# A change to a kernel

A Trainium2 kernel in raw Bass. Each change is traced through the code before it is run; then its result is given, and at the end why.

## The inputs

From the reference program:

~~~python
D_MODEL = 1024
BATCH = 1
SEQ = 256
DEPTH = 2
D_MIX = D_MODEL
C_CONV = D_MIX // 4
NSA_HEADS = 4
HEAD_DIM = 64
C_NSA = NSA_HEADS * HEAD_DIM
C_SGU = D_MIX // 4
C_POOL = D_MIX // 4
CONV_K = 31
CMP_LEN = 32
CMP_STRIDE = 16
SEL_LEN = 64
SEL_TOPK = 16
WINDOW = 512
Q_BLOCK = 128
SGU_CHUNK = 128
SGU_GROUPS = 4
POOL_WINDOWS = (2, 4, 8, 16)
FFN_DIM = 2816
FFN_CONV_K = 3
ROPE_THETA = 10000.0
RMS_EPS = 1e-6
LN_EPS = 1e-5
NEG_INF = -1e30
FORCE_SCORE = 1e6
N_IN = 2 * C_CONV + C_NSA + 6 * HEAD_DIM + 3 * NSA_HEADS + 2 * C_SGU + C_POOL
DEPTH_2 = 1
GRID_W = 64
CTX_LEN = 256
MIX_WIDTH = D_MODEL
FOURIER_HEAD_DIM = 64
FOURIER_WIDTH = MIX_WIDTH // 4
FOURIER_HEADS = FOURIER_WIDTH // FOURIER_HEAD_DIM
SSD_WIDTH = MIX_WIDTH - FOURIER_WIDTH
SSD_HEAD_DIM = 64
SSD_HEADS = SSD_WIDTH // SSD_HEAD_DIM
SSD_GROUPS = 4
SSD_STATE = 128
GROUP_STATE = SSD_GROUPS * SSD_STATE
CONV_WIDTH = 3
CHUNK = 128
D_FF = 2816
N_MOD = 9
MACARON_WEIGHT = 0.5
EPS = 1e-6
def setup_inputs(seed=0):
    out = dict(first_inputs(seed))
    for name, value in second_inputs(seed + 1).items():
        if name != "x":
            out[name + "_2"] = value
    return out
def setup_inputs(seed=0):
    import zlib
    import numpy as np
    out = dict(_drawn_inputs(seed))
    spreads = {}
    factors = {'conv_ln_b': 5.433,
     'nsa_pe_k': 8.0,
     'sgu_ln_g': 3.207,
     'sgu_ln_b': 7.948,
     'ctx_2': 41.056,
     'ada_b_2': 3.747,
     'ffn1_norm_pre_2': 3.212,
     'ffn1_norm_post_2': 3.855,
     'conv_b_2': 8.0,
     'd_skip_2': 184.833,
     'ffn2_norm_pre_2': 3.46,
     'ffn2_norm_post_2': 4.361,
     'nsa_pe_v': 2.799,
     'c_ctx_2': 5.181,
     'ssd_norm_2': 2.809}
    for name, (base, spread) in spreads.items():
        noise = np.random.default_rng([zlib.crc32(name.encode()), seed]).standard_normal(out[name].shape)
        drawn = base * np.exp(spread * noise) if base else spread * noise
        out[name] = jnp.asarray(drawn.astype(out[name].dtype))
    for name, factor in factors.items():
        out[name] = (out[name] * factor).astype(out[name].dtype)
    return out
~~~

## The kernel

This version passes the check below. Parts that the changes do not touch are left out, as marked.

~~~python
from contextlib import ExitStack
import numpy as np
import concourse.bass as bass
from concourse import mybir
from concourse.alu_op_type import AluOpType as ALU
ACT = mybir.ActivationFunctionType
F32 = mybir.dt.float32
F32R = mybir.dt.float32r
AX_X = mybir.AxisListType.X
P = 128
T = 256
D = 1024
KD = D // P
FF = 2816
FB = FF // P
LAYERS = 2
RING = 3
CHUNK = 2048
DVE_PART = 1280
PAD = 30
N_CMP = 15
HEADS1 = 4
W1_COLS = 1932
GATE_COL = 1152
SGU_COL = 1164
POOL_COL = 1676
MIX1_CHUNKS = 8
OUT_CHUNKS = 4
UP_CHUNKS = FB
DOWN_CHUNKS = FB // 2
LAYER_CHUNKS = MIX1_CHUNKS + OUT_CHUNKS + UP_CHUNKS + DOWN_CHUNKS
# ... lines 32 to 38 stand in the diff
CTX_PROJ_CHUNKS = 6
MIX2_COLS = 2840
V_NORM = 0
V_SSDN, V_ADAB, V_ROWS = 48, 54, 126
V_CW, V_CB, V_ROWS2 = 0, 42, 56
R_MIX_PRE, R_MIX_POST, R_FFN_PRE, R_FFN_POST = 0, 8, 16, 24
R_DW, R_DWB, R_CLG, R_CLB, R_PSC, R_SGB, R_ROWS = 32, 94, 96, 98, 100, 102, 106
def tables():
    i = np.arange(P)
    blk = lambda m: np.kron(np.eye(2), m)
    cols = {}
    cols["ident"] = np.eye(P)
    cols["ones"] = np.ones((P, P))
    row, col = i[:, None], i[None, :]
# ... lines 53 to 118 left out
    def __init__(self, sem, per=1):
        self.sem, self.per = sem, per
    def after(self, call, steps=None):
        return call * self.per + (self.per if steps is None else steps)
class Place:
    def __init__(self, fixed, turns=0):
        self.fixed, self.turns = fixed, turns
    def at(self, steps, turns=0):
        return Place(self.fixed + steps, self.turns + turns)
    @property
    def slot(self):
        return self.fixed % RING
    @property
    def reused(self):
        return self.fixed >= RING or not isinstance(self.turns, int) or self.turns > 0
    def count(self, steps=0):
        return self.turns * RING + (self.fixed + steps)
    def landed(self):
        return self.turns * 32 + 32 * (self.fixed // RING + 1)
class Steps:
    def __init__(self, eng, sem):
        self.eng, self.sem, self.base, self.n = eng, sem, 0, 0
# ... lines 141 to 151 left out
def build(nc, names, ins, out, at, at1, at2):
    a = dict(zip(names, ins))
    ctx = ExitStack()
    with ctx:
        def sb(name, shape, dt=F32):
            return ctx.enter_context(nc.sbuf_tensor(name, shape, dt))
        def sem(name):
            return ctx.enter_context(nc.semaphore(name))
# ... lines 160 to 162 left out
        K = {k: tab[:, o:o + w] for k, (o, w) in at.items()}
# ... lines 164 to 169 left out
        work = sb("work", [P, KD, T])
# ... lines 171 to 173 left out
        vcol = sb("vcol", [P, R_ROWS])
        fcol = sb("fcol", [P, 2, 88])
        csil = sb("csil", [P, 2, KD])
        mod = sb("mod", [P, ADA_BLOCKS, 2])
        before = nc.sbuf_bytes_remaining
        with ExitStack() as one_ctx:
            def one_(name, shape, dt=F32):
                return one_ctx.enter_context(nc.sbuf_tensor(name, shape, dt))
            vrow = one_("vrow", [R_ROWS, P])
            perow = one_("perow", [32, P])
            pecol = one_("pecol", [P, 32])
            frow = one_("frow", [88, 2, P])
# ... lines 186 to 206 left out
            K.update({k: tab1[:, o:o + w] for k, (o, w) in at1.items()})
# ... lines 208 to 210 left out
        cT = sb("cT", [P, KD, T])
        h0 = cT[:].rearrange("p k t -> p (k t)")[:, 0:GROUPS * 2 * GW].rearrange("p (g d c) -> p g d c", g=GROUPS, d=2)
        xrow = sb("xrow", [P, 2, P])
        xcol = sb("xcol", [P, 2, P])
# ... lines 215 to 223 left out
        with ExitStack() as turn_ctx:
            def tmp(name, shape, dt=F32):
                return turn_ctx.enter_context(nc.sbuf_tensor(name, shape, dt))
# ... lines 227 to 244 left out
            outt = pT[:].rearrange("p b h k -> p (b h k)")[:, 0:2 * D].rearrange("p (t d) -> p t d", t=2)
# ... lines 246 to 250 left out
        with ExitStack() as turn_ctx:
            def tmp(name, shape, dt=F32):
                return turn_ctx.enter_context(nc.sbuf_tensor(name, shape, dt))
# ... lines 254 to 257 left out
        with ExitStack() as turn_ctx:
            def tmp(name, shape, dt=F32):
                return turn_ctx.enter_context(nc.sbuf_tensor(name, shape, dt))
# ... lines 261 to 279 left out
        ada = [sb(f"ada{i}", [P, KD, P]) for i in range(RING)]
        lin = ctx.enter_context(nc.psum_tensor("lin", [P, RING, 512], F32))
        acc = ctx.enter_context(nc.psum_tensor("acc", [P, 4, 512], F32))
        misc = ctx.enter_context(nc.psum_tensor("misc", [P, 512], F32))
# ... lines 284 to 300 left out
        e_xc = event("input_copied", 4)
        e_vt = event("vectors_turned", 1)
        e_vc = event("vectors_copied", 1)
# ... lines 304 to 333 left out
        (t_vt, t_vc, t_gn, d_tr, d_x, d_e, d_a, d_dt, d_cs, d_cc, c_w, c_xt, c_bt, c_bc, c_xw, c_h, c_hc, f_p, f_pc, f_f,
# ... lines 335 to 401 left out
        def split_high(act, n, width=CHUNK):
            act.wait_ge(s_raw[n.slot], n.landed())
            if n.reused:
                act.wait_ge(s_used, n.count(1 - RING))
            nc.scalar.activation(whi[n.slot][:, 0:width], raw[n.slot][:, 0:width], ACT.Copy).then_inc(s_hi, 1)
        def split_low(eng, n, width=CHUNK):
# ... lines 408 to 413 left out
        def by_threes(eng, n_steps, body, steps=None, per=0):
# ... lines 415 to 426 left out
        def base(layer):
            return Place(STREAM0, 0).at(0, layer * (LAYER_CHUNKS // RING))
        STREAM0 = 0
        TOTAL = STREAM0 + LAYERS * LAYER_CHUNKS
# ... lines 431 to 451 left out
        def load_mixer_vectors(eng, layer):
            rows = lambda n: one(a[n], layer).rearrange("(r p) -> r p", p=P)
            for r0, name, k in ((R_MIX_PRE, "norm_mix_pre", 8), (R_MIX_POST, "norm_mix_post", 8),
# ... lines 455 to 457 left out
                eng.dma_start(vrow[r0:r0 + k, :], rows(name)).then_inc(s_par, 16)
            eng.dma_start(vrow[R_DW:R_DW + 62, :], one(a["conv_dw_w"], layer).rearrange("k (b p) -> (k b) p", p=P)).then_inc(s_par, 16)
            eng.dma_start(vrow[R_SGB:R_SGB + 4, :], one(a["sgu_b"], layer)).then_inc(s_par, 16)
            eng.dma_start(perow[:, 0:64], one(a["nsa_pe_k"], layer)).then_inc(s_par, 16)
            eng.dma_start(perow[:, 64:128], one(a["nsa_pe_v"], layer)).then_inc(s_par, 16)
# ... lines 463 to 481 left out
        def load_ffn_params(eng, layer):
            rows = one(a["ffn_conv_w"], layer).rearrange("k (b p) -> k b p", p=P)
            eng.dma_start(frow[0:44, 0, :], rows[0]).then_inc(s_fpar, 16)
            eng.dma_start(frow[44:88, 0, :], rows[1]).then_inc(s_fpar, 16)
            eng.dma_start(frow[0:44, 1, :], rows[2]).then_inc(s_fpar, 16)
            eng.dma_start(frow[44:88, 1, :], one(a["ffn_conv_b"], layer).rearrange("(b p) -> b p", p=P)).then_inc(s_fpar, 16)
# ... lines 488 to 490 left out
        def sum_step(k):
            return mm(misc[:, 0:T], K["ones"], work[:, k, :], start=(k == 0), stop=(k == KD - 1), skip_group_check=True)
        def root_act(act, c):
            act.wait_ge(e_ss.sem, e_ss.after(c))
            nc.scalar.activation(root[:], misc[:, 0:T], ACT.Sqrt, bias=K["eps6"], scale=1.0 / D).then_inc(e_rt.sem, 1)
# ... lines 496 to 498 left out
        def pre_pe(pe, c):
            for k in range(KD):
                pe.wait_ge(e_sq.sem, e_sq.after(c, k + 1))
                i = sum_step(k)
            i.then_inc(e_ss.sem, 1)
        def pre_act(act, c, x, x_ready, shift=None, between=None):
            for k in range(KD):
                x_ready(act, k)
                nc.scalar.activation(work[:, k, :], x[:, k, :], ACT.Square).then_inc(e_sq.sem, 1)
            if between:
                between()
            root_act(act, PRE(c))
            for k in range(KD):
                act.wait_ge(e_nv.sem, e_nv.after(c, k + 1))
                if shift:
                    i = nc.scalar.activation(hhi[:, k, :], work[:, k, :], ACT.Identity, bias=shift(k))
                else:
                    i = nc.scalar.activation(hhi[:, k, :], work[:, k, :], ACT.Copy)
                i.then_inc(e_nh.sem, 1)
        def pre_dve(dve, st, c, x, gain, shift=None):
            rstd_dve(dve, st, PRE(c))
            for k in range(KD + 1):
# ... lines 521 to 526 left out
                if shift:
                    i = dve.scalar_tensor_tensor(out=hlo[:, k - 1, :], in0=work[:, k - 1, :], scalar=shift(k - 1),
# ... lines 529 to 563 left out
        def x_updated(eng, c, k=KD - 1):
            eng.wait_ge(e_xe.sem, e_xe.after(c, k // 2 + 1))
            if k > 0:
                eng.wait_ge(e_xo.sem, e_xo.after(c, (k + 1) // 2))
        def after_post(c):
            return lambda eng, k: x_updated(eng, c, k)
# ... lines 570 to 599 left out
        def ffn_pe(pe, f, n0, post, more=lambda down, j, turn: None, before_sums=lambda: None):
            def up(j, turn):
# ... lines 602 to 608 left out
                for s in range(2):
                    for k in range(KD):
                        if static and j == 0 and s == 0:
                            pe.wait_ge(e_h.sem, e_h.after(PRE_OF(f), k + 1))
                        i = mm3(lin[:, n.slot, s * T:(s + 1) * T], [t[:, s, k, :] for t in w], hhi[:, k, :],
# ... lines 614 to 629 left out
        def ffn1_act(act, f, n0, width=lambda k: CHUNK):
# ... lines 631 to 633 left out
            def high(i, slot):
                act.wait_ge(e_pr.sem, f * FB + i + 1)
                nc.scalar.activation(ahi[:, bass.ds(i, 1), :].squeeze(1), prod[:, slot, :], ACT.Copy).then_inc(e_ah.sem, 1)
            def step(j, turn):
# ... lines 638 to 643 left out
                split_high(act, n0.at(j + 2, turn))
# ... lines 645 to 648 left out
                for s in range(2):
                    b = i + s * FB
                    nc.scalar.activation(taps[:, j, s, :], lin[:, slot, s * T:(s + 1) * T], ACT.Identity,
                                         bias=fcol[:, 1, bass.ds(b + 44, 1)], scale=fcol[:, 1, bass.ds(b, 1)])\
                        .then_inc(e_c0.sem, 1) if s else \
                        nc.scalar.activation(taps[:, j, s, :], lin[:, slot, s * T:(s + 1) * T], ACT.Identity,
                                             bias=fcol[:, 1, bass.ds(b + 44, 1)], scale=fcol[:, 1, bass.ds(b, 1)])
# ... lines 656 to 659 left out
        def ffn1_dve(dve, st, f, n0):
            def step(j, turn):
# ... lines 662 to 665 left out
                for tap in (1, 0):
                    d = 2 - tap
                    for s in range(2):
                        ins = dve.scalar_tensor_tensor(
                            out=taps[:, j, s, d:T], in0=lin[:, slot, s * T:(s + 1) * T - d],
                            scalar=fcol[:, 0, bass.ds(i + (s * FB + 44 * tap), 1)], in1=taps[:, j, s, d:T],
# ... lines 672 to 696 left out
        def ffn2_act(act, f, n0):
            def high(i, slot):
                act.wait_ge(e_cv.sem, f * FB + i + 1)
                nc.scalar.activation(ahi[:, bass.ds(i, 1), :].squeeze(1), prod[:, slot, :], ACT.Copy).then_inc(e_ah.sem, 1)
            def step(j, turn):
                i = turn * RING + j
                split_high(act, n0.at(j + 2, turn))
# ... lines 704 to 708 left out
                nc.scalar.activation(gel[:, j, :], lin[:, n0.at(j).slot, 0:T], ACT.Silu).then_inc(e_sg.sem, 1)
            by_threes(act, UP_CHUNKS, step)
            high(FB - 1, (FB - 1) % RING)
        def ffn2_dve(dve, f, n0):
            def step(j, turn):
                split_low(dve, n0.at(j + 2, turn))
                dve.wait_ge(e_sg.sem, (f - LAYERS) * FB + turn * RING + (j + 1))
                dve.tensor_tensor(prod[:, j, :], gel[:, j, :], lin[:, n0.at(j).slot, T:2 * T], ALU.mult).then_inc(e_cv.sem, 1)
# ... lines 717 to 722 left out
            def step(j, turn):
                i = turn * RING + j
                split_low(pool, n0.at(j + 2, turn))
                if not (isinstance(turn, int) and turn == 0 and j == 0):
                    low(i - 1, (j - 1) % RING)
            by_threes(pool, UP_CHUNKS, step)
            low(FB - 1, (FB - 1) % RING)
        def down_split(eng, n0, split, after=2, first_steps=None):
            def step(j, turn):
                static = isinstance(turn, int)
                if not (static and RING * turn + j + 2 >= DOWN_CHUNKS + after):
                    split(eng, n0.at(UP_CHUNKS + j + 2, turn))
                if first_steps and static and turn == 0:
# ... lines 736 to 752 stand in the diff
            rows_pe(pe, n, lambda h: hhi[:, 2 * pair + h, :], lambda h: hlo[:, 2 * pair + h, :], first, 2 * L if last else None,
                    lambda h: None)
        def heads(h):
            return slice(64 * (h % 2), 64 * (h % 2) + 64), h // 2
        ROUNDS = ((0, 0, "acc", 0), (1, 0, "acc", 1), (0, 1, "acc", 2), (1, 1, "acc", 2))
        def round_scores(r):
            branch, tb, where, b = ROUNDS[r]
            keys = (tb + 1) * P
            t = acc if where == "acc" else lin
            if tb == 0:
# ... lines 763 to 781 stand in the diff
                n = n0.at(j)
                width, offs = (140, (0, 12)) if j == 2 else (256, (0, P))
                cols_pe(pe, n, lin[:, n.slot, :], 2,
                        (lambda k: pe.wait_ge(e_h.sem, e_h.after(2 * L, k + 1))) if j == 0 else None, width, offs)
            def scores(r):
                branch, tb, _, _ = ROUNDS[r]
                s = round_scores(r)
                for h in (0, 2, 1, 3):
                    ps, hp = heads(h)
                    i = mm(s[:, h, :], qrot[ps, hp, tb * P:(tb + 1) * P], krot[ps, branch, 0:(tb + 1) * P])
                    if h == 2:
                        st(i)
                i.then_inc(m_sc.sem, 1)
            blk = 0
            def turn(r):
# ... lines 797 to 799 left out
                for kb in range(tb + 1):
                    if blk >= 2:
                        pe.wait_ge(m_pc.sem, m_pc.after(L, blk - 1))
                    for h in range(HEADS1):
                        i = pe.transpose(acc[:, blk % 2, h * P:(h + 1) * P], prob[:, h, kb * P:(kb + 1) * P], K["ident"])
# ... lines 805 to 809 left out
            for j in range(2):
                mm(acc[:, 0, j * T:(j + 1) * T], K["rope_turn"], qT[:, j, :])
            for b in range(2):
                mm(acc[:, 1, b * T:(b + 1) * T], K["twice"][0:64, :], kvT[0:64, 1 + b, :])
                i = mm(acc[:, 2, b * T:(b + 1) * T], K["twice_turn"][0:64, :], kvT[0:64, 1 + b, :])
            i.then_inc(m_rope.sem, 1)
            for b in range(3):
                for t in range(2):
                    o = (2 * b + t) * P
                    dst = acc[:, 3, o:o + P] if b < 2 else misc[:, t * P:(t + 1) * P]
                    i = pe.transpose(dst, kvT[:, 1 + b, t * P:(t + 1) * P], K["ident"])
# ... lines 821 to 856 left out
            for t in range(2):
                for b in range(2):
                    i = pe.transpose(lin[:, 2, t * T + b * P:t * T + (b + 1) * P], vT[:, b, t * P:(t + 1) * P], K["ident"])
            i.then_inc(m_vx.sem, 1)
            for g in range(4):
                i = pe.transpose(lin[:, 0, g * P:(g + 1) * P], wsp[:, g, :], K["ident"])
# ... lines 863 to 865 left out
            for t in range(2):
                pe.wait_ge(m_pc.sem, m_pc.after(L, 5 + t))
                for h in range(HEADS1):
                    i = pe.transpose(acc[0:N_CMP, t, h * P:(h + 1) * P], probc[:, t * 4 + h, 0:N_CMP], K["ident"])
# ... lines 870 to 890 left out
            for b in range(2):
                i = mm(lin[:, 0, b * T:(b + 1) * T], pw[:, b, :], pooled[:, b, :])
            i.then_inc(m_pm.sem, 1)
            pe.wait_ge(m_cy.sem, m_cy.after(L))
            for b in range(2):
                i = mm(misc[:, 0:T], K["ones"], convy[:, b, :], start=(b == 0), stop=(b == 1))
# ... lines 897 to 899 left out
            for p in range(OUT_CHUNKS):
                cat_pe(pe, L, n0.at(MIX1_CHUNKS + p), p, p == 0, p == OUT_CHUNKS - 1)
                if p == 0:
                    pe.wait_ge(m_cq.sem, m_cq.after(L))
                    for b in range(2):
                        i = mm(misc[:, T:2 * T], K["ones"], sig[:, b, :], start=(b == 0), stop=(b == 1))
# ... lines 906 to 911 left out
        def mixer1_act(act, st, L, n0):
            def split(j):
                split_high(act, n0.at(j + 2), 1120 if j + 2 == 2 else CHUNK)
            def take(j):
                act.wait_ge(s_used, n0.count(j + 1))
                src = lin[:, n0.at(j).slot, :].rearrange("p (b t) -> p b t", b=2)
                dst, fn = ((qT[:], ACT.Copy), (kvT[:, 0:2, :], ACT.Copy), (kvT[:, 2:4, :], ACT.Copy), (aT[:], ACT.Copy),
                           (sig[:], ACT.Sigmoid), (uT[:], ACT.Gelu_apprx_tanh), (vT[:], ACT.Gelu_apprx_tanh),
                           (zpad[:, :, 16:16 + T], ACT.Copy))[j]
                nc.scalar.activation(dst, src, fn).then_inc(m_ev.sem, 1)
            blk = 0
            def copies(count):
                nonlocal blk
                for _ in range(count):
                    act.wait_ge(m_pt.sem, m_pt.after(L, blk + 1))
                    nc.scalar.activation(pT[:, blk, :, :], acc[:, blk % 2, :].rearrange("p (h k) -> p h k", h=4),
                                         ACT.Copy).then_inc(m_pc.sem, 1)
# ... lines 929 to 943 left out
            nc.scalar.activation(vtok[:], acc[:, 3, :].rearrange("p (b c) -> p b c", b=4)[:, :, 64:128], ACT.Copy)
# ... lines 945 to 954 left out
            nc.scalar.activation(kc[:, 0:N_CMP], misc[:, 272:272 + N_CMP], ACT.Copy)
            nc.scalar.activation(vc[:], misc[0:N_CMP, 288:352], ACT.Copy).then_inc(m_kcc.sem, 1)
# ... lines 957 to 968 left out
            split_high(act, n0.at(MIX1_CHUNKS + 2))
            copies(2)
            act.wait_ge(m_bn.sem, m_bn.after(L))
            nc.scalar.activation(srt[:, 0:2], mv[:, :, 1], ACT.Sqrt, bias=K["eps5"]).then_inc(m_br.sem, 1)
            for t in range(2):
                act.wait_ge(m_pt.sem, m_pt.after(L, 7 + t))
                nc.scalar.activation(pcT[0:N_CMP, 4 * t:4 * t + 4, :], acc[0:N_CMP, t, :].rearrange("p (h k) -> p h k", h=4),
                                     ACT.Copy).then_inc(m_pc.sem, 1)
            act.wait_ge(m_pm.sem, m_pm.after(L))
            for b in range(2):
                i = nc.scalar.activation(work[:, 6 + b, :], lin[:, 0, b * T:(b + 1) * T], ACT.Copy,
                                         scale=vcol[:, R_PSC + b:R_PSC + b + 1])
            i.then_inc(m_cpool.sem, 1)
            for pos in range(3):
# ... lines 983 to 985 left out
                nc.scalar.activation(hhi[:, 2 * p:2 * p + 2, :], work[:, 2 * p:2 * p + 2, :], ACT.Copy).then_inc(m_cah.sem, 1)
            act.wait_ge(m_cc.sem, m_cc.after(L))
            nc.scalar.activation(sig[:], convy[:], ACT.Square).then_inc(m_cq.sem, 1)
            split_high(act, n0.at(MIX1_CHUNKS + 3))
            act.wait_ge(m_cs.sem, m_cs.after(L, 2))
            nc.scalar.activation(croot[:], misc[:, T:2 * T], ACT.Sqrt, bias=K["eps5"], scale=1.0 / T).then_inc(m_cr.sem, 1)
            act.wait_ge(m_cn.sem, m_cn.after(L))
            for b in range(2):
                i = nc.scalar.activation(work[:, b, :], convy[:, b, :], ACT.Silu, bias=vcol[:, R_CLB + b:R_CLB + b + 1],
                                         scale=vcol[:, R_CLG + b:R_CLG + b + 1])
            st(i)
            nc.scalar.activation(hhi[:, 0:2, :], work[:, 0:2, :], ACT.Copy).then_inc(m_cah.sem, 1)
            for j in (4, 5):
                split_high(act, n0.at(MIX1_CHUNKS + j))
        m_cpool = event("pool_scaled", 1)
        def mixer1_dve(dve, st, L, n0):
# ... lines 1002 to 1007 left out
            for half in range(2):
                i = dve.tensor_tensor(cbuf[:, 16 * half:16 * half + 16, :], src[:, :, half:half + N_CMP],
                                      pecol[:, 16 * half:16 * half + 16].unsqueeze(2).broadcast_to([P, 16, N_CMP]), ALU.add)
# ... lines 1011 to 1014 left out
            cos = K["cos"].unsqueeze(1).broadcast_to([P, 2, T])
            sin = K["sin"].unsqueeze(1).broadcast_to([P, 2, T])
# ... lines 1017 to 1027 left out
            def conv(t0, t1):
                for k in range(t0, t1):
                    for b in range(2):
                        w = vcol[:, R_DW + 2 * k + b:R_DW + 2 * k + b + 1]
                        if k == 0:
                            i = dve.tensor_scalar(convy[:, b, :], glu[:, b, 0:T], w, vcol[:, R_DWB + b:R_DWB + b + 1],
# ... lines 1034 to 1043 left out
            def highest(r):
# ... lines 1045 to 1050 left out
                bar = K["bar_le"].unsqueeze(1).broadcast_to([P, 4, P])
# ... lines 1052 to 1075 left out
            bar = K["cmp_bar"].rearrange("p (t k) -> p t k", t=2)[:, :, 0:N_CMP]
# ... lines 1077 to 1095 left out
            seen = K["cmp_seen"].rearrange("p (t k) -> p t k", t=2)[:, :, 0:N_CMP]
# ... lines 1097 to 1105 left out
            for t in range(2):
                i = dve.bn_stats(bns[:, t, :], lin[:, 2, t * T:(t + 1) * T])
# ... lines 1108 to 1112 left out
            dve.tensor_tensor(wspT[:], lin[:, 0, :].rearrange("p (g t) -> p g t", g=4),
                              K["col_ge"].unsqueeze(1).broadcast_to([P, 4, P]), ALU.mult).then_inc(m_ws.sem, 1)
# ... lines 1115 to 1117 left out
            for t in range(2):
                i = dve.tensor_scalar(vn[:, t, :], lin[:, 2, t * T:(t + 1) * T], mv[:, t, 0:1], srt[:, 2 + t:3 + t],
# ... lines 1120 to 1144 left out
        def mixer1_pool(pool, st, L, n0):
# ... lines 1146 to 1151 left out
            for b in range(2):
# ... lines 1153 to 1157 left out
                for h in range(2):
                    q = slice(64 * h, 64 * h + 64)
                    i = pool.tensor_tensor(pooled[q, b, :], psum2[q, 2 * b + h, 16:W],
                                           K["inv_count"][q, b * T:(b + 1) * T], ALU.mult)
# ... lines 1162 to 1177 left out
        def ada_load(sp, L, down, j, turn):
            for t, slot in ada_blocks(down, j, turn):
                if L or down or not (isinstance(turn, int) and turn == 0):
                    sp.wait_ge(e_ad.sem, L * ADA_LAYER + t + (1 - RING))
                sp.dma_start(ada[slot][:], a["ada_w_2"][0].rearrange("(k p) c -> p k c", p=P)
                             [:, :, bass.ds(t * P + L * ADA_LAYER * P, P)]).then_inc(s_ada[slot], 16)
        def ada_pe(pe, L, down, j, turn):
            for t, slot in ada_blocks(down, j, turn):
# ... lines 1186 to 1188 left out
                for k in range(KD):
                    i = mm(misc[:, bass.ds(2 * t + T, 2)], ada[slot][:, k, :], csil[:, :, k], start=(k == 0), stop=(k == KD - 1))
                i.then_inc(e_ad.sem, 1)
        N_P2 = 18 * 16
        def load_second_params(eng, part):
            rows = lambda name: a[name].rearrange("o (r p) -> (o r) p", p=P)
            go = lambda dst, src: eng.dma_start(dst, src).then_inc(s_p2, 16)
            if part == 0:
                for j, name in enumerate(("ffn1_norm_pre_2", "ffn1_norm_post_2", "mix_norm_pre_2", "mix_norm_post_2",
                                          "ffn2_norm_pre_2", "ffn2_norm_post_2")):
                    go(xrow[8 * j:8 * j + 8, 0, :], rows(name))
            elif part == 1:
                go(tab2[:], a["tables_2"])
                go(xrow[V_SSDN:V_SSDN + 6, 0, :], rows("ssd_norm_2"))
                go(xrow[V_ADAB:V_ADAB + ADA_BLOCKS, 0, :], rows("ada_b_2"))
                go(xrow[V_CW:V_CW + 3 * CONV_BLOCKS, 1, :], a["conv_w_2"][0].rearrange("k (b p) -> (k b) p", p=P))
                go(xrow[V_CB:V_CB + CONV_BLOCKS, 1, :], rows("conv_b_2"))
                go(skip_all[:], a["d_skip_2"].broadcast_to([P, SSD_HEADS]))
            else:
                go(drow[:, 0, :], a["dt_bias_2"].rearrange("o d h -> o (d h)").broadcast_to([P, 24]))
                go(drow[:, 1, :], a["a_log_2"].rearrange("o d h -> o (d h)").broadcast_to([P, 24]))
                for h in range(4):
                    q = 64 * (h % 2)
# ... lines 1212 to 1224 stand in the diff
                dve.scalar_tensor_tensor(out=gain2[:, g, :], in0=mod[:, (3 * stage + 1) * KD:(3 * stage + 2) * KD, who], scalar=1.0,
                                         in1=xcol[:, 0, 16 * stage:16 * stage + 8], op0=ALU.add, op1=ALU.mult)
            for g, (who, stage) in enumerate(((1, 0), (0, 0), (0, 1), (0, 2))):
                i = dve.scalar_tensor_tensor(out=gain2[:, 5 + g, :], in0=mod[:, (3 * stage + 2) * KD:(3 * stage + 3) * KD, who],
                                             scalar=1.0 if stage == 1 else 0.5, in1=xcol[:, 0, 16 * stage + 8:16 * stage + 16],
                                             op0=ALU.mult, op1=ALU.mult)
            for h in range(2):
                q = 64 * h
                i = dve.tensor_copy(dsk[q:q + 64, :], skip_all[q:q + 64, :].rearrange("p (q h) -> p h q", h=2)[:, h])
            i.then_inc(t_gn.sem, 1)
            dve.wait_ge(t_gn.sem, 1)
        gain = lambda g: (lambda k: gain2[:, g, k:k + 1])
        shift = lambda who, stage: (lambda k: mod[:, 3 * stage * KD + k, who:who + 1])
# ... lines 1238 to 1252 left out
        def proj_pe(pe, n0, js, base_a, base_d, pre):
            reads = chunk_reads(js)[0]
            for idx, j in enumerate(js):
# ... lines 1256 to 1259 left out
                cols_pe(pe, n, lin[:, n.slot, :], 2 if j < 11 else 1,
                        (lambda k: pe.wait_ge(e_h.sem, e_h.after(pre, k + 1))) if idx == 0 else None,
                        256 if j < 11 else P)
        def proj_act(act, n0, js, base_d, cv_, first, dt_):
# ... lines 1264 to 1269 left out
            for idx, j in enumerate(js):
                split_high(act, n0.at(idx + 2), proj_width(js, idx + 2))
                act.wait_ge(s_used, n0.count(idx + 1))
                ps = lin[:, n0.at(idx).slot, :].rearrange("p (b t) -> p b t", b=2)
                if 4 <= j < 11:
                    for b in range(2):
                        blk = 2 * (j - 4) + b
                        i = nc.scalar.activation(cv_[:, blk - first, :], ps[:, b, :], ACT.Identity,
                                                 bias=xcol[:, 1, V_CB + blk:V_CB + blk + 1],
                                                 scale=xcol[:, 1, CONV_BLOCKS + blk:CONV_BLOCKS + blk + 1])
# ... lines 1280 to 1283 left out
                elif j == 11:
                    nc.scalar.activation(dt_[:], ps[:, 0, :], ACT.Copy).then_inc(p_ea, 1)
                elif j == 0:
                    nc.scalar.activation(uf[:], ps, ACT.Copy).then_inc(p_ea, 1)
# ... lines 1288 to 1290 left out
        def proj_dve(dve, st, n0, js, base_d, cv_, first):
            q = 0
            for idx, j in enumerate(js):
# ... lines 1294 to 1298 left out
                ps = lin[:, n0.at(idx).slot, :].rearrange("p (b t) -> p b t", b=2)
                for tap in (0, 2):
                    for b in range(2):
                        blk = 2 * (j - 4) + b
                        w = xcol[:, 1, tap * CONV_BLOCKS + blk:tap * CONV_BLOCKS + blk + 1]
# ... lines 1304 to 1313 left out
        def steps_turned_pe(pe, c, dt_, copied):
            pe.wait_ge(p_ea, copied)
            for t in range(2):
                i = pe.transpose(misc[:, t * P:(t + 1) * P], dt_[:, t * P:(t + 1) * P], K["ident"])
            i.then_inc(d_tr.sem, 1)
        def steps_pe(pe, c):
            pe.wait_ge(d_dt.sem, d_dt.after(c))
            for t in range(2):
                for d in range(2):
# ... lines 1323 to 1326 left out
                    i = mm(dst, K[own], small[:, DA_, t, 12 * d:12 * d + 12], start=True, stop=other is None)
                    if other is not None:
                        i = mm(dst, K["ones"], small[:, DA_, other, 12 * d:12 * d + 12], start=False, stop=True)
# ... lines 1330 to 1335 left out
        def steps_dve(dve, st, c, between=lambda: None):
# ... lines 1337 to 1356 left out
            between()
# ... lines 1358 to 1360 left out
        def x_turned(q0, q1):
            src = acc[:, 2 + q0 // 4] if q0 < 8 else lin[:, 0]
            return src[:, (q0 % 4) * P:(q0 % 4 + q1 - q0) * P]
        def ctx_turned_pe(pe):
            pe.wait_ge(p_si, CTX_ND)
            for t in range(2):
                for b in range(4):
                    i = pe.transpose(acc[:, t, b * P:(b + 1) * P], ctx_cv[:, 6 + b, t * P:(t + 1) * P], K["ident"])
            i.then_inc(c_bt.sem, 1)
            for t in range(2):
                for b in range(6):
                    q = 6 * t + b
                    i = pe.transpose(x_turned(q, q + 1), ctx_cv[:, b, t * P:(t + 1) * P], K["ident"])
# ... lines 1374 to 1383 left out
        def ctx_parts_act(act):
# ... lines 1385 to 1387 left out
            nc.scalar.activation(btok[:], acc[:, 0:2, :], ACT.Copy).then_inc(c_bc.sem, 1)
        def ctx_state_act(act):
            act.wait_ge(c_h.sem, 1)
            nc.scalar.activation(h0, acc[:, :, 0:2 * GW].rearrange("p g (d c) -> p g d c", d=2), ACT.Copy).then_inc(c_hc.sem, 1)
# ... lines 1392 to 1425 left out
        def fourier_act(act):
            act.wait_ge(f_p.sem, 1)
            nc.scalar.activation(pcs, acc[:, 0:2, :].rearrange("p t (b c) -> p t b c", b=2), ACT.Copy).then_inc(f_pc.sem, 1)
            act.wait_ge(f_f.sem, 1)
            nc.scalar.activation(uf[:], acc[:, 2, :].rearrange("p (b t) -> p b t", b=2), ACT.Copy).then_inc(f_fc.sem, 1)
            act.wait_ge(f_y.sem, 1)
            nc.scalar.activation(work[:, 0:2, :], acc[:, 3, :].rearrange("p (b t) -> p b t", b=2), ACT.Copy).then_inc(f_yc.sem, 1)
# ... lines 1433 to 1440 left out
        def mixer2_pe(pe, n0):
# ... lines 1442 to 1449 left out
            for t in range(2):
                for b in range(6):
                    q = 6 * t + b
                    i = pe.transpose(lin[:, q // 4, (q % 4) * P:(q % 4 + 1) * P], cv[:, 4 + b, t * P:(t + 1) * P], K["ident"])
# ... lines 1454 to 1456 left out
            for d, own in enumerate(("col_ge", "col_le")):
                for l in range(2):
                    dst = misc[0:12, (2 * d + l) * P:(2 * d + l + 1) * P]
                    other = 1 - l if (l == 1) == (d == 0) else None
                    i = mm(dst, small[:, DA_, l, 12 * d:12 * d + 12], K[own], start=True, stop=other is None)
                    if other is not None:
                        i = mm(dst, small[:, DA_, other, 12 * d:12 * d + 12], K["ones"], start=False, stop=True)
# ... lines 1464 to 1476 left out
            for h in range(SSD_HEADS):
# ... lines 1478 to 1492 left out
                for t in range(2):
                    i = mm(lin[head_rows(h), p % RING, 0:T], xtok[:, t, 64 * h:64 * h + 64], mt[:, h % 2, t, :], start=(t == 0), stop=(t == 1))
# ... lines 1495 to 1508 left out
        def mixer2_act(act, n0):
            steps_act(act, 1)
            nc.scalar.activation(pick_head, K2["pick_head"][0:SSD_HEADS, :], ACT.Copy)
            nc.scalar.activation(pick_pair, K2["pick_pair"][0:SSD_HEADS, :], ACT.Copy)
            fourier_act(act)
            split_high(act, n0.at(2))
            act.wait_ge(x_cb.sem, 1)
            nc.scalar.activation(cb[:], acc[:].rearrange("p g (i t) -> p g i t", i=2), ACT.Copy).then_inc(x_cbc.sem, 1)
            act.wait_ge(x_csr.sem, 1)
            nc.scalar.activation(csr[:], misc[0:12, :].rearrange("p (d t) -> p d t", d=2), ACT.Copy)
            nc.scalar.activation(csr_hi, misc[0:12, :], ACT.Copy).then_inc(x_csc.sem, 1)
# ... lines 1520 to 1531 left out
            nc.scalar.activation(grt[:], misc[0:4, 0:T], ACT.Sqrt, bias=K["eps6"][0:4, :], scale=1.0 / GW).then_inc(x_gr.sem, 1)
            for p in range(OUT_CHUNKS):
# ... lines 1534 to 1537 left out
                nc.scalar.activation(hhi[:, 2 * p:2 * p + 2, :], work[:, 2 * p:2 * p + 2, :], ACT.Copy).then_inc(x_ch.sem, 1)
            for j in (3, 4, 5):
                split_high(act, n0.at(j))
        def mixer2_dve(dve, st, n0):
            steps_dve(dve, st, 1, lambda: split_low(dve, n0.at(2)))
            dve.wait_ge(x_xt.sem, 1)
            dve.tensor_copy(xtok[:].rearrange("p t c -> p (t c)"), lin[:].rearrange("p b c -> p (b c)")).then_inc(x_xc.sem, 1)
# ... lines 1545 to 1558 left out
            def pair_output(p):
                dve.wait_ge(x_y.sem, 2 * p + 2)
                w = work[:, 2 + p, :]
                st(dve.scalar_tensor_tensor(out=w, in0=cv[:, 4 + p, :], scalar=dsk[:, p:p + 1], in1=lin[:, p % RING, 0:T],
# ... lines 1563 to 1594 left out
            for p in range(6):
                dve.scalar_tensor_tensor(out=work[:, 2 + p, :], in0=work[:, 2 + p, :], scalar=xcol[:, 0, V_SSDN + p:V_SSDN + p + 1],
# ... lines 1597 to 1610 left out
        AFTER1 = LAYERS * LAYER_CHUNKS
        FFN_CHUNKS = UP_CHUNKS + DOWN_CHUNKS
        N_CTX = Place(AFTER1)
        N_CTXP = Place(AFTER1 + FFN_CHUNKS)
        N_FFN1 = Place(AFTER1 + FFN_CHUNKS + CTX_PROJ_CHUNKS)
# ... lines 1616 to 1618 left out
        out_bank = lambda half, t: (lin[:, 0, :], lin[:, 1, :], lin[:, 2, :], misc[:])[2 * half + t]
        END = N_FFN2.count(FFN_CHUNKS)
        @block.sync
        def _(sp):
            sp.dma_start(tab[:], a["tables"]).then_inc(s_tab, 16)
            sp.dma_start(outt, a["x"].rearrange("o (t p) d -> p (o t) d", p=P)).then_inc(s_x, 16)
            sp.wait_ge(s_fpar, N_FPAR)
            for L in range(LAYERS):
# ... lines 1627 to 1652 left out
            ffn(N_FFN1, 1)
            proj_load(sp, N_PROJ, X_JS)
            for p in range(OUT_CHUNKS):
                load_rows(sp, N_OUT2.at(p), a["w_out_2"][0], 2 * P * p)
            ffn(N_FFN2, 2)
            for half in range(2):
                sp.wait_ge(s_outr, half + 1)
                sp.dma_start(out.rearrange("o (t p) d -> p (o t) d", p=P)[:, :, 512 * half:512 * half + 512],
                             outt[:, :, 512 * half:512 * half + 512]).then_inc(s_out, 16)
            sp.wait_ge(s_out, 32)
        @block.tensor
        def _(pe):
            st = Steps(pe, s_st["pe"])
            pe.wait_ge(s_tab, 16)
# ... lines 1667 to 1673 stand in the diff
                mixer1_pe(pe, st, L, n0)
                pre_pe(pe, 2 * L + 1)
                ffn_pe(pe, L, n0.at(MIX1_CHUNKS + OUT_CHUNKS), 2 * L + 1, lambda down, j, turn: ada_pe(pe, L, down, j, turn),
# ... lines 1677 to 1684 stand in the diff
            proj_pe(pe, N_CTXP, CTX_JS, 0, 0, 5)
            steps_turned_pe(pe, 0, ctx_dt, CTX_NA)
            ctx_turned_pe(pe)
            steps_pe(pe, 0)
            pe.wait_ge(d_cc.sem, 1)
            pre_pe(pe, 6)
            ctx_state_pe(pe)
            ffn_pe(pe, 3, N_FFN1, 5, lambda down, j, turn:
                   pe.wait_ge(c_hc.sem, 1) if down and j == 0 and isinstance(turn, int) and turn == 0 else None)
            pre_pe(pe, 7)
            proj_pe(pe, N_PROJ, X_JS, CTX_NA, CTX_ND, 7)
            mixer2_pe(pe, N_OUT2)
            pre_pe(pe, 8)
            ffn_pe(pe, 4, N_FFN2, 7)
            for half in range(2):
                for k in range(4 * half, 4 * half + 4):
                    x_updated(pe, 7, k)
                    for t in range(2):
                        i = pe.transpose(out_bank(half, t)[:, (k % 4) * P:(k % 4 + 1) * P], xT[:, k, t * P:(t + 1) * P], K["ident"])
                i.then_inc(s_fin, 1)
        @block.scalar
        def _(act):
            st = Steps(act, s_st["act"])
            queue = nc.scalar
            queue.dma_start(crow[0:8, :], a["c_2"].rearrange("o (k p) -> (o k) p", p=P)).then_inc(s_crow, 16)
            queue.dma_start(crow[8:16, :], a["c_ctx_2"].rearrange("(k p) -> k p", p=P)).then_inc(s_crow, 16)
            load_mixer_vectors(queue, 0)
            load_ffn_params(queue, 0)
            queue.dma_start(tab1[:], a["tables_1"]).then_inc(s_tab1, 16)
            act.wait_ge(s_tab, 16)
            act.wait_ge(e_ct, 1)
# ... lines 1716 to 1730 stand in the diff
                post_act(act, 2 * L, n0.count(MIX1_CHUNKS + OUT_CHUNKS))
                pre_act(act, 2 * L + 1, xT, after_post(2 * L))
                n1 = n0.at(MIX1_CHUNKS + OUT_CHUNKS)
                ffn1_act(act, L, n1)
                def parameters(j):
                    if j == 0:
                        act.wait_ge(s_used, n0.count(MIX1_CHUNKS + OUT_CHUNKS))
                        act.wait_ge(m_cal.sem, m_cal.after(L))
                        act.wait_ge(m_vw.sem, m_vw.after(L))
                    if L + 1 < LAYERS:
                        if j == 0:
                            load_mixer_vectors(queue, L + 1)
                        elif j == 1:
                            load_ffn_params(queue, L + 1)
                            load_gate_weights(queue, L + 1)
                        else:
                            load_mixer_weights(queue, L + 1)
                    else:
                        if j == 0:
                            act.wait_ge(s_zero, 3)
                        load_second_params(queue, j)
                down_split(act, n1, split_high, 2, parameters)
                if L + 1 == LAYERS:
                    act.wait_ge(e_ad.sem, ADA_BLOCKS)
# ... lines 1755 to 1762 stand in the diff
            pre_act(act, 5, cT, after_post(4), shift(1, 1))
            proj_act(act, N_CTXP, CTX_JS, 0, ctx_cv, 4, ctx_dt)
            steps_act(act, 0)
            pre_act(act, 6, xT, lambda eng, k: None, shift(0, 0), between=lambda: ctx_parts_act(act))
            ctx_state_act(act)
            ffn2_act(act, 3, N_FFN1)
            down_split(act, N_FFN1, split_high, 2)
            post_act(act, 5, N_PROJ.count())
            pre_act(act, 7, xT, after_post(5), shift(0, 1))
            proj_act(act, N_PROJ, X_JS, CTX_ND, cv, 0, dtT)
            mixer2_act(act, N_OUT2)
            post_act(act, 6, N_FFN2.count())
            pre_act(act, 8, xT, after_post(6), shift(0, 2))
            ffn2_act(act, 4, N_FFN2)
            down_split(act, N_FFN2, split_high, 0)
            post_act(act, 7, END)
            for half in range(2):
                act.wait_ge(s_fin, half + 1)
                for t in range(2):
                    i = nc.scalar.activation(outt[:, t, 512 * half:512 * half + 512], out_bank(half, t), ACT.Copy)
                i.then_inc(s_outr, 1)
        @block.vector
        def _(dve):
            st = Steps(dve, s_st["dve"])
            dve = nc.vector
            turn_in_dve(dve, 0, xT)
            split_low(dve, Place(0))
            col = lambda r: (lambda k: vcol[:, r + k:r + k + 1])
            for L in range(LAYERS):
                n0 = base(L)
                dve.wait_ge(e_vc.sem, e_vc.after(L))
                pre_dve(dve, st, 2 * L, xT, col(R_MIX_PRE))
                if not L:
                    split_low(dve, Place(1))
                mixer1_dve(dve, st, L, n0)
                post_dve(dve, st, 2 * L, col(R_MIX_POST), xT)
                pre_dve(dve, st, 2 * L + 1, xT, col(R_FFN_PRE))
                n1 = n0.at(MIX1_CHUNKS + OUT_CHUNKS)
                ffn1_dve(dve, st, L, n1)
                down_split(dve, n1, split_low, 1)
                dve.wait_ge(e_ad.sem, e_ad.after(L))
                dve.tensor_copy(mod[:, L * ADA_LAYER:(L + 1) * ADA_LAYER, :],
# ... lines 1805 to 1812 stand in the diff
            post_dve(dve, st, 4, gain(5), cT)
            pre_dve(dve, st, 5, cT, gain(1), shift(1, 1))
            proj_dve(dve, st, N_CTXP, CTX_JS, 0, ctx_cv, 4)
            steps_dve(dve, st, 0)
            ctx_state_dve(dve, st)
            pre_dve(dve, st, 6, xT, gain(2), shift(0, 0))
            ffn2_dve(dve, 3, N_FFN1)
            down_split(dve, N_FFN1, split_low, 2)
            post_dve(dve, st, 5, gain(6), xT)
            pre_dve(dve, st, 7, xT, gain(3), shift(0, 1))
            proj_dve(dve, st, N_PROJ, X_JS, CTX_ND, cv, 0)
            mixer2_dve(dve, st, N_OUT2)
            post_dve(dve, st, 6, gain(7), xT)
            pre_dve(dve, st, 8, xT, gain(4), shift(0, 2))
# ... lines 1827 to 1830 left out
        def _(pool):
# ... lines 1832 to 1837 left out
            split_low(pool, Place(0))
            split_low(pool, Place(1))
            for L in range(LAYERS):
# ... lines 1841 to 1844 left out
                if L + 1 == LAYERS:
# ... lines 1846 to 1851 left out
            post_pool(pool, 4, cT)
# ... lines 1853 to 1887 left out
~~~

## The check

Each version is built for the chip and then run in the instruction-level simulator with its race detector on. The run must end, and the outputs must be finite and agree with the reference within bounds. A version can fail by a data race, a semaphore race, a deadlock, NaN or inf, wrong values, a read of memory that it has not written, or a refusal by the build. The simulator fills memory that was never written with NaN and refuses most reads of bytes that still belong to an earlier tile. The race detector takes semaphore waits and drains, with what follows from them, as order. Queue order serves between TensorE's matmuls and transposes, except in the row-tile case below; on another engine it does not order a compute instruction's write after an earlier compute instruction's read, whatever the distance. It also counts as data races, when nothing orders them, two engines on one PSUM bank and 32-partition quadrant, reads included; two matmuls from different row tiles of one tiling mode into one bank and quadrant; and two Pool instructions in which different Q7 cores both read or both write the same 16 partitions, the cores being counted from each operand's start partition. A wait on an engine's compute instruction covers its earlier compute instructions. Most reads of SBUF or PSUM bytes last written under another tensor's name are refused, padding included.

## Change 1, to the kernel above

~~~diff
--- before.py
+++ after.py
@@ -32,7 +32,6 @@
 OUT1_ORDER = (3, 2, 1, 0)
 ADA_BLOCKS = 72
 ADA_LAYER = ADA_BLOCKS // LAYERS
-SUMS = 504
 SSD_HEADS, GROUPS, GW = 12, 4, 192
 CONV_BLOCKS = 14
 MIX2_CHUNKS = 12
@@ -736,17 +735,20 @@
                     first_steps(j)
             by_threes(eng, DOWN_CHUNKS, step)
         PRE_OF = lambda f: 2 * f + 1 if f < LAYERS else 2 * f
-        def turn_in_pe(pe, x):
+        turn_bank = lambda c, q: lin[:, q + 1, :] if c and q < 2 else acc[:, q, :]
+        def turn_in_pe(pe, c, x):
             for q in range(4):
+                if c and q == 2:
+                    x_updated(pe, 2 * LAYERS - 1)
                 for k in (2 * q, 2 * q + 1):
                     for t in range(2):
                         o = (k % 2) * T + t * P
-                        i = pe.transpose(acc[:, q, o:o + P], x(t)[:, k * P:(k + 1) * P], K["ident"])
+                        i = pe.transpose(turn_bank(c, q)[:, o:o + P], x(t)[:, k * P:(k + 1) * P], K["ident"])
                 i.then_inc(e_xt.sem, 1)
         def turn_in_dve(dve, c, xt):
             for q in range(4):
                 dve.wait_ge(e_xt.sem, e_xt.after(c, q + 1))
-                dve.tensor_copy(xt[:, 2 * q:2 * q + 2, :], acc[:, q, :].rearrange("p (k t) -> p k t", k=2)).then_inc(e_xc.sem, 1)
+                dve.tensor_copy(xt[:, 2 * q:2 * q + 2, :], turn_bank(c, q).rearrange("p (k t) -> p k t", k=2)).then_inc(e_xc.sem, 1)
         def cat_pe(pe, L, n, pos, first, last):
             pair = OUT1_ORDER[pos]
             pe.wait_ge(m_cal.sem, m_cal.after(L, pos + 1))
@@ -763,19 +765,17 @@
                 return t[:, b, :].rearrange("p (h k) -> p h k", h=4)
             return t[:, b:b + 2, :].rearrange("p b (h k) -> p (b h) k", h=2)
         def mixer1_pe(pe, st, L, n0):
-            if L:
-                x_updated(pe, 2 * L - 1)
             if not L:
                 pe.wait_ge(s_tab1, 16)
             pe.wait_ge(s_par, L * N_PAR + N_PAR)
             pe.wait_ge(s_fpar, L * N_FPAR + N_FPAR)
-            pe.transpose(misc[:, 0:R_ROWS], vrow[:], K["ident"][0:R_ROWS, 0:R_ROWS])
-            pe.transpose(misc[:, 128:160], perow[:], K["ident"][0:32, 0:32])
+            pe.transpose(lin[:, 0, 0:R_ROWS], vrow[:], K["ident"][0:R_ROWS, 0:R_ROWS])
+            pe.transpose(lin[:, 0, 128:160], perow[:], K["ident"][0:32, 0:32])
             for j in range(2):
-                i = pe.transpose(misc[:, 256 + 88 * j:256 + 88 * j + 88], frow[:, j, :], K["ident"][0:88, 0:88])
+                i = pe.transpose(lin[:, 0, 256 + 88 * j:256 + 88 * j + 88], frow[:, j, :], K["ident"][0:88, 0:88])
             i.then_inc(e_vt.sem, 1)
+            pre_pe(pe, 2 * L)
             pe.wait_ge(e_vc.sem, e_vc.after(L))
-            pre_pe(pe, 2 * L)
             def project(j):
                 if j >= RING:
                     pe.wait_ge(m_ev.sem, m_ev.after(L, j + 1 - RING))
@@ -1212,13 +1212,12 @@
                     go(fw[q:q + 64, h // 2, q:q + 64], a["fourier_w_2"][0, h])
         def second_start_pe(pe):
             pe.wait_ge(s_p2, N_P2)
-            x_updated(pe, 2 * LAYERS - 1)
-            pe.transpose(misc[:, 0:V_ROWS], xrow[0:V_ROWS, 0, :], K["ident"][0:V_ROWS, 0:V_ROWS])
-            pe.transpose(misc[:, P:P + V_ROWS2], xrow[0:V_ROWS2, 1, :], K["ident"][0:V_ROWS2, 0:V_ROWS2]).then_inc(t_vt.sem, 1)
+            pe.transpose(lin[:, 0, 0:V_ROWS], xrow[0:V_ROWS, 0, :], K["ident"][0:V_ROWS, 0:V_ROWS])
+            pe.transpose(lin[:, 0, P:P + V_ROWS2], xrow[0:V_ROWS2, 1, :], K["ident"][0:V_ROWS2, 0:V_ROWS2]).then_inc(t_vt.sem, 1)
         def second_start_dve(dve, st):
             dve.wait_ge(t_vt.sem, 1)
-            dve.tensor_copy(xcol[:, 0, 0:V_ROWS], misc[:, 0:V_ROWS])
-            dve.tensor_copy(xcol[:, 1, 0:V_ROWS2], misc[:, P:P + V_ROWS2]).then_inc(t_vc.sem, 1)
+            dve.tensor_copy(xcol[:, 0, 0:V_ROWS], lin[:, 0, 0:V_ROWS])
+            dve.tensor_copy(xcol[:, 1, 0:V_ROWS2], lin[:, 0, P:P + V_ROWS2]).then_inc(t_vc.sem, 1)
             dve.wait_ge(t_vc.sem, 1)
             st(dve.tensor_tensor(mod[:], mod[:], xcol[:, 0, V_ADAB:V_ADAB + ADA_BLOCKS].unsqueeze(2).broadcast_to([P, ADA_BLOCKS, 2]), ALU.add))
             for g, (who, stage) in enumerate(((1, 0), (1, 1), (0, 0), (0, 1), (0, 2))):
@@ -1667,7 +1666,7 @@
             pe.wait_ge(s_crow, 32)
             pe.transpose(misc[:, 0:16], crow[:], K["ident"][0:16, 0:16]).then_inc(e_ct, 1)
             pe.wait_ge(s_x, 16)
-            turn_in_pe(pe, lambda t: outt[:, t, :])
+            turn_in_pe(pe, 0, lambda t: outt[:, t, :])
             pe.wait_ge(e_cs, 1)
             for L in range(LAYERS):
                 n0 = base(L)
@@ -1677,8 +1676,7 @@
                        lambda: pe.wait_ge(e_am.sem, e_am.after(L)))
             second_start_pe(pe)
             pe.wait_ge(s_ctx, 32)
-            turn_in_pe(pe, lambda t: ada[t][:].rearrange("p k c -> p (k c)"))
-            pe.wait_ge(t_gn.sem, 1)
+            turn_in_pe(pe, 1, lambda t: ada[t][:].rearrange("p k c -> p (k c)"))
             pre_pe(pe, 4)
             ffn_pe(pe, 2, N_CTX, 4)
             pre_pe(pe, 5)
@@ -1716,15 +1714,16 @@
             nc.scalar.activation(csil[:].rearrange("p v k -> p (v k)"), misc[:, 0:16], ACT.Silu).then_inc(e_cs, 1)
             for L in range(LAYERS):
                 n0 = base(L)
-                act.wait_ge(e_vt.sem, e_vt.after(L))
-                if L:
-                    x_updated(act, 2 * L - 1)
-                nc.scalar.activation(vcol[:], misc[:, 0:R_ROWS], ACT.Copy)
-                nc.scalar.activation(pecol[:], misc[:, 128:160], ACT.Copy)
-                nc.scalar.activation(fcol[:], misc[:, 256:256 + 176].rearrange("p (j r) -> p j r", j=2), ACT.Copy).then_inc(e_vc.sem, 1)
+                def vectors():
+                    act.wait_ge(e_vt.sem, e_vt.after(L))
+                    nc.scalar.activation(vcol[:], lin[:, 0, 0:R_ROWS], ACT.Copy)
+                    nc.scalar.activation(pecol[:], lin[:, 0, 128:160], ACT.Copy)
+                    nc.scalar.activation(fcol[:], lin[:, 0, 256:256 + 176].rearrange("p (j r) -> p j r", j=2), ACT.Copy)\
+                        .then_inc(e_vc.sem, 1)
+                    if not L:
+                        split_high(act, Place(0))
                 pre_act(act, 2 * L, xT, after_post(2 * L - 1) if L else
-                        (lambda eng, k: eng.wait_ge(e_xc.sem, k // 2 + 1)),
-                        between=None if L else lambda: split_high(act, Place(0)))
+                        (lambda eng, k: eng.wait_ge(e_xc.sem, k // 2 + 1)), between=vectors)
                 if not L:
                     split_high(act, Place(1))
                 mixer1_act(act, st, L, n0)
@@ -1755,8 +1754,10 @@
                     for t in range(2):
                         queue.dma_start(ada[t][:].rearrange("p k c -> p (k c)"), a["ctx_2"][0, t * P:(t + 1) * P, :]).then_inc(s_ctx, 16)
                 post_act(act, 2 * L + 1, n0.count(LAYER_CHUNKS))
-            act.wait_ge(t_gn.sem, 1)
-            pre_act(act, 4, cT, lambda eng, k: eng.wait_ge(e_xc.sem, 4 + k // 2 + 1), shift(1, 0))
+            def ctx_turned(eng, k):
+                x_updated(eng, 2 * LAYERS - 1, k)
+                eng.wait_ge(e_xc.sem, 4 + k // 2 + 1)
+            pre_act(act, 4, cT, ctx_turned, shift(1, 0), between=lambda: act.wait_ge(t_gn.sem, 1))
             ffn2_act(act, 2, N_CTX)
             down_split(act, N_CTX, split_high, 2)
             post_act(act, 4, N_CTXP.count())
@@ -1805,8 +1806,8 @@
                                 misc[:, T:T + 2 * ADA_LAYER].rearrange("p (b v) -> p b v", v=2)).then_inc(e_am.sem, 1)
                 split_low(dve, n1.at(UP_CHUNKS + DOWN_CHUNKS + 1))
                 post_dve(dve, st, 2 * L + 1, col(R_FFN_POST), xT)
+            turn_in_dve(dve, 1, cT)
             second_start_dve(dve, st)
-            turn_in_dve(dve, 1, cT)
             pre_dve(dve, st, 4, cT, gain(0), shift(1, 0))
             ffn2_dve(dve, 2, N_CTX)
             down_split(dve, N_CTX, split_low, 2)
~~~

### Trace

1. The hunks, in order.
 - `SUMS = 504` is deleted.
 - `turn_bank` is added. `turn_in_pe` and `turn_in_dve` for call 1 use lin banks 1 and 2 for q = 0, 1 and acc banks 2 and 3 for q = 2, 3. PE waits `x_updated(pe, 3)` at q = 2.
 - `mixer1_pe` loses `x_updated(pe, 2 * L - 1)`. The vector transposes move from misc to lin bank 0, and `pre_pe(pe, 2 * L)` now precedes the `e_vc` wait.
 - `second_start_pe` and `second_start_dve` use lin bank 0 instead of misc. The PE `x_updated` is gone.
 - The tensor block passes c and loses `pe.wait_ge(t_gn.sem, 1)`.
 - The scalar block moves the vector copies into `vectors`, called as `between`. For L = 0 `split_high(act, Place(0))` is its tail.
 - `pre_act(act, 4, ...)` uses `ctx_turned`, and its t_gn wait moves into `between`.
 - On DVE `turn_in_dve(dve, 1, cT)` comes before `second_start_dve`.

2. `SUMS`: no printed line uses the name. The value 504 matches no printed misc offset. A use in the left-out lines cannot be excluded by the print, and the verdict does not rest on one.

3. Shapes in lin bank 0. The vector transposes fill columns 0:106, 128:160, 256:344 and 344:432, all below 512 fp32. The second start fills 0:126 and 128:184. Call 1 uses o = (k % 2) * 256 + t * 128, so at most 512. Each output is one bank, written by PE and read by ACT or DVE, which is legal. The Trainium skill's PSUM page says a first matmul clears bits and not data, so each later transpose in the bank keeps its neighbours' values.

4. L = 0, is there a cycle? PE: call 0 transposes (e_xt 1..4), waits e_cs, then s_par and s_fpar, transposes to lin 0, e_vt = 1, then `pre_pe(pe, 0)` waiting e_sq 1..8. ACT: squares wait e_xc 1..4, supplied by DVE from e_xt. Then `vectors` waits e_vt ≥ 1, copies, e_vc = 1, splits chunk 0, then `root_act` waits e_ss. DVE's `split_low(dve, Place(0))` needs the high part from ACT, which needs only e_vt and the raw load. The load needs s_fpar, whose DMAs ACT issues before its first wait in the printed order. PE then passes e_vc. No wait points back, so this closes.

5. L = 0 memory. misc was read by ACT into csil, and PE waits `e_cs` before the layer loop, so the sums at misc[:, 0:T] are ordered. acc was read by DVE in call 0. PE's first use of acc in the mixer follows e_vc, and ACT increments e_vc only after waiting e_xc = 4. Lin bank 0 goes to `project(0)` only after e_vc, thus after the three ACT reads, since a wait covers the earlier ones. Meanwhile PE writes misc only and DVE reads acc only, so no bank is shared.

6. L = 1, lin bank 0 without the x_updated wait. Which reader could be late? Layer 0's up chunks have counts 12 to 33. Count 33 (i = 21) is in slot 33 % 3 = 0, so the bank is freshly used. ACT reads it for the first tap (e_c0) and DVE for `for tap in (1, 0)`. The product follows, `high` turns it into ahi and increments e_ah. PE's down rows consume block 21 of ahi, although the waiting line is left out (614 to 629). That consumption must follow both lin reads, and down output goes to acc. PE's transposes come after the down rows and the post sums. Printed lines give no later reader of lin in the post norm.

7. L = 1, acc. Post norm 1 still reads acc while PE transposes to lin 0 and sums in misc. PE reaches acc only after `e_vc.after(1)` = 2. ACT increments that after the squares, whose k = 7 wait is `e_xe.after(c, 4)` and `e_xo.after(c, 4)`. All updates are complete, so acc is free. The removed wait is replaced transitively.

8. L = 1, misc. Sum k = 0 overwrites misc[:, 0:T] after e_sq for call 2, k = 0. ACT issued that square after waiting x_updated(…, 0). An update needs the reciprocal root, which needs ACT's `root_act` read of misc, so that read has completed. The DVE copy of misc[:, T:...] into mod carries e_am, and `before_sums` made PE wait on it before the post sums. Closed for the bank as well.

9. L = 1, overwriting vcol, pecol and fcol. Does DVE's or Pool's `post(1)` still read vcol[R_FFN_POST...]? `vectors` runs as `between`, after the loop over k has waited all even and all odd updates. DVE's gain reads lie before those updates. fcol's readers in the taps precede the products. DVE keeps its `e_vc` wait before the new values. Closed by the position of `between()` after the squares loop.

10. L = 1, work. Square k = 0 now starts when only the first even update is done, instead of all of them. It writes work[:, 0, :] only. For k = 1 the waits are e_xe + 1 and e_xo + 1; for k = 7, 4 and 4. Each square waits for the update that consumed the same slice. PE's post-sum reads of work precede the root and hence any update. Closed.

11. Second start on PE. It writes lin 0, then lin 1 and 2, with no x_updated. Layer 1's up chunks were the last users and PE passed the down rows, as in step 6. At q = 2, `x_updated(pe, 3)` precedes acc 2 and 3, and DVE's post norm 3 stands before `turn_in_dve` in its program, so no cycle forms. e_xt runs 5, 6, 7, 8; DVE waits 4 + q + 1, equal.

12. Could DVE reading lin 0 in `second_start_dve` meet PE there? N_CTX = Place(90), slot 0, so `ffn_pe(pe, 2, ...)` writes that bank first. The direct t_gn wait is gone. The first matmul waits `e_h.after(PRE_OF(2), k + 1)` with PRE_OF(2) = 4. That h comes from ACT's and DVE's pre norm 4: ACT passed `between=lambda: act.wait_ge(t_gn.sem, 1)` before its root, and DVE's work is after its own t_gn wait. t_gn follows both xcol copies and all four cT copies. Lin 0, 1, 2 and acc 2, 3 are released.

13. `pre_act(act, 4, ...)`: `ctx_turned` waits x_updated(3, k), freeing work slice k, and e_xc ≥ 4 + k // 2 + 1, giving cT. `shift(1, 0)` reads mod only after `between`, so after t_gn. `pre_pe(pe, 4)` writes misc after e_sq, which follows ACT's post root read. DVE reads no misc there now.

14. DVE's earlier cT write: cT is allocated after the one_ctx region and may cover its tiles. The write now follows e_xt ≥ 5, so PE is past layer 1's mixer and FFN, but the even and odd updates are only guaranteed on DVE's own side. Pool's pending odd updates use x and work, of which work is a global name. The xcol, xrow and cT tiles are distinct. mod's same-engine reuse is ordered because t_vt follows PE's e_am wait. The left-out lines show no contrary reader here.

15. Weighing: every removed wait has a replacement through e_vc, ctx_turned, the q = 2 wait or t_gn before the root. The riskiest new access is the first FFN matmul into lin bank 0 after DVE's xcol copies, closed by `e_h.after(PRE_OF(f), k + 1)` with t_gn before the root. The remaining doubt is in left-out lines: SUMS and the cT overlay. The forecast is that the version passes.

Verdict before the run: it passes the check (chance of passing: 87 in 100).

### Result

The version passed the check.

## Why change 1 passed

A near version failed with a data race:

~~~text
RaceCondition: Single-core race (core 0)
WRITE(work) without proper synchronization with prior op READ(work) which is Pool instruction #231, but this WRITE is only synchronized with Pool instructions through #228.
Prior Instruction I-13699 :  PL TensorTensor wait:S[post_scaled_ready]>=13 out=[dt.float32@xT_set:[[2048, 128], [1, 256]]] in=[dt.float32@xT_set:[[2048, 128], [1, 256]], dt.float32@work_set:[[2048, 128], [1, 256]]] op=AluOpType.add  update:S[residual_even_blocks_updated]++1
[cut]
~~~

From that version to this one:

~~~diff
--- before.py
+++ after.py
@@ -1755,6 +1755,8 @@
                         queue.dma_start(ada[t][:].rearrange("p k c -> p (k c)"), a["ctx_2"][0, t * P:(t + 1) * P, :]).then_inc(s_ctx, 16)
                 post_act(act, 2 * L + 1, n0.count(LAYER_CHUNKS))
-            pre_act(act, 4, cT, lambda eng, k: eng.wait_ge(e_xc.sem, 4 + k // 2 + 1), shift(1, 0),
-                    between=lambda: act.wait_ge(t_gn.sem, 1))
+            def ctx_turned(eng, k):
+                x_updated(eng, 2 * LAYERS - 1, k)
+                eng.wait_ge(e_xc.sem, 4 + k // 2 + 1)
+            pre_act(act, 4, cT, ctx_turned, shift(1, 0), between=lambda: act.wait_ge(t_gn.sem, 1))
             ffn2_act(act, 2, N_CTX)
             down_split(act, N_CTX, split_high, 2)
~~~

The tightest place is `work` at the start of the context phase. The Pool residual adds of post norm 3 read `work`, and ACT's squares in `pre_act(act, 4, cT, ...)` overwrite it. Change 1 removes the early `x_updated` from `second_start_pe` and ACT's leading `act.wait_ge(t_gn.sem, 1)`. `x_updated(eng, 2 * LAYERS - 1, k)` in `ctx_turned` now makes each square wait for the updates up to its block.

The near version waited only for `e_xc`. That orders DVE's turned copies and DVE's earlier work. It reaches Pool only through PE, whose `x_updated(pe, 2 * LAYERS - 1)` stands at `q == 2`. Squares of blocks 0 to 3 depend on q = 0 and 1, so no Pool update orders them. The message fits: a write of `work` against a Pool `TensorTensor` that reads `work` and updates `residual_even_blocks_updated`, the write being synchronized with Pool only through #228, not #231. It does not name the writing instruction; an ACT square of block 0 or 2 is likely.

In the kernel before change 1, `x_updated` in `second_start_pe` preceded `t_gn`, for which ACT waited.

The deciding rule is from the stated check and the message: a write after another engine's read needs waits that order it.

On a chip. No chip run of this version is shown, and a pass in the simulator leaves that open.

The trace in hindsight. The forecast was right. Step 13 decided it: `ctx_turned` "waits x_updated(3, k), freeing work slice k". Step 14 is false where it says "Pool's pending odd updates": the message shows Pool incrementing `residual_even_blocks_updated`. For the same reason "the even and odd updates are only guaranteed on DVE's own side" is false, since the even ones are Pool's. Step 15 named a lin bank as the riskiest access, though the near version broke on `work`. Steps 6, 7, 9 and 14 rested partly on left-out lines: the down rows' wait and output bank, the post norm's reads and its gain reads, and the cT overlay. The pass settles, for the checker, the doubts about `SUMS` and that overlay.

To carry over. When a wait is moved later or onto another engine's path, check for each early block which engine still reads the shared scratch, and whether the remaining waits reach that engine before the block is overwritten.
